# A change to a kernel

A Trainium2 kernel in raw Bass. Each change is traced through the code before it is run; then its result is given, and at the end why.

## The inputs

From the reference program:

~~~python
D_MODEL = 1024
BATCH = 1
SEQ = 512
DEPTH = 2
GRID_W = 64
CTX_LEN = 256
N_MIXERS = 2
N_A_LAYERS = (DEPTH + 1) // 2
N_B_LAYERS = DEPTH // 2
CHUNK = 64
EPS = 1e-6
N_MOD = 6
A_HEADS = 8
A_DK = D_MODEL // 16
A_DV = D_MODEL // 8
A_PROJ = 2 * A_HEADS * A_DK + 2 * A_HEADS * A_DV + 4 * A_HEADS
CONV_W = 5
B_HEADS = 8
B_DK = D_MODEL // B_HEADS
B_DV = D_MODEL // B_HEADS
B_PROJ = 2 * B_HEADS * B_DK + 2 * B_HEADS * B_DV
ROPE_BASE = 10000.0
N_EXPERTS = 16
EXPERT_FF = D_MODEL
CAPACITY_FACTOR = 2
DEPTH_2 = 1
MIX_WIDTH = D_MODEL
DA_HEADS = 4
DA_QK_DIM = 64
DA_V_DIM = 2 * DA_QK_DIM
DA_WIDTH = DA_HEADS * DA_V_DIM
GLA_HEADS = 4
GLA_V_DIM = 64
GLA_K_DIM = GLA_V_DIM // 2
GLA_WIDTH = GLA_HEADS * GLA_V_DIM
GLA_GATE_RANK = 16
GLA_GATE_NORM = 16.0
GLA_CHUNK = 64
POOL_WINDOWS = (2, 4, 8, 16)
POOL_GROUPS = 4
POOL_WIDTH = MIX_WIDTH - DA_WIDTH - GLA_WIDTH
POOL_GROUP_DIM = POOL_WIDTH // POOL_GROUPS
DA_Q_COLS = DA_HEADS * 2 * DA_QK_DIM
DA_V_COLS = DA_WIDTH
def setup_inputs(seed=0):
    out = dict(first_inputs(seed))
    for name, value in second_inputs(seed + 1).items():
        if name != "x":
            out[name + "_2"] = value
    return out
def setup_inputs(seed=0):
    import zlib
    import numpy as np
    out = dict(_drawn_inputs(seed))
    spreads = {}
    factors = {'norm_mix_g': 4.553,
     'norm_ffn_g': 4.888,
     'mlstm_conv_b': 8.0,
     'mlstm_igate_b': 8.0,
     'mlstm_head_norm_g': 5.833,
     'ret_group_norm_g': 8.0,
     'lambda_vecs_2': 5.166,
     'gla_gate_b_2': 5.596}
    for name, (base, spread) in spreads.items():
        noise = np.random.default_rng([zlib.crc32(name.encode()), seed]).standard_normal(out[name].shape)
        drawn = base * np.exp(spread * noise) if base else spread * noise
        out[name] = jnp.asarray(drawn.astype(out[name].dtype))
    for name, factor in factors.items():
        out[name] = (out[name] * factor).astype(out[name].dtype)
    return out
~~~

## The kernel

This version passes the check below. Parts that the changes do not touch are left out, as marked.

~~~python
from contextlib import ExitStack
import numpy as np
import concourse.bass as bass
from concourse import mybir
F32 = mybir.dt.float32
U32 = mybir.dt.uint32
ACT = mybir.ActivationFunctionType
ALU = mybir.AluOpType
AX_X = mybir.AxisListType.X
P = 128
D = 1024
KT = D // P
LAT, CTX = 512, 256
TOK = LAT + CTX
LT, CT = LAT // P, CTX // P
TT = LT + CT
# ... lines 17 to 19 left out
HEADS = 8
A_DK, DV = 64, 128
CONV_W = 5
EXPERTS = 16
# ... lines 24 to 27 left out
GLA_HEADS, GLA_DK, GLA_DV, GLA_RANK, GLA_CHUNK = 4, 32, 64, 16, 64
# ... lines 29 to 43 left out
BOTH = ((0, LAT), (LAT, TOK))
LATENT = ((0, LAT),)
class Signals:
    AT_ONCE = 70
    over = []
    def __init__(self, nc, stage):
        self.nc, self.stage, self.by_name = nc, stage, {}
    def __getitem__(self, name):
        if name not in self.by_name:
            self.by_name[name] = self.nc.alloc_semaphore(f"{self.stage}_{name}")
        return self.by_name[name]
    def release(self):
        Signals.over.extend(self.by_name.values())
        if len(Signals.over) >= Signals.AT_ONCE:
            Signals.clear(self.nc)
    @staticmethod
    def clear(nc):
        nc.clear_and_free_semaphores(list(Signals.over))
        Signals.over.clear()
        nc.all_engine_barrier()
class Steps:
    def __init__(self, eng, sem, at=0):
        self.eng, self.sem, self.at = eng, sem, at
# ... lines 67 to 72 left out
        sb = lambda n, s: ctx.enter_context(nc.sbuf_tensor(n, s, F32))
        self.x = sb("x_feat", [P, KT, TOK])
        self.h = sb("h_feat", [P, KT, TOK])
        self.sumsq = sb("sumsq", [P, TOK])
# ... lines 77 to 87 left out
def square_sums(ctx, nc, K, name, parts, ready, sq=None, pairs=False):
    if sq is None:
        sq = ctx.enter_context(nc.sbuf_tensor(f"{name}_sq", [P, 2, TOK], F32))
    def squares(act, sig, c=None):
        if pairs:
            which = [u for u in ((2 * c - 2, 2 * c - 1) if c < len(parts) // 2 - 1 else range(2 * c - 2, 2 * c + 2)) if u >= 0]
        else:
            which = range(len(parts))
        for u in which:
            k, a, b = parts[u]
            ready(act, sig, u)
            if u >= 2:
                act.wait_ge(sig["sq_summed"], u - 1)
            act.activation(sq[:, u % 2, a:b], K.x[:, k, a:b], ACT.Square).then_inc(sig["sq_squared"], 1)
    def sums(pool, sig):
        step = Steps(pool, sig["sq_summed"])
# ... lines 104 to 110 left out
class Feed:
    SLOTS = 4
    def __init__(self, nc, ctx, name, layers):
        self.layers = layers
        self.first = [0]
# ... lines 116 to 118 left out
        self.slots = ctx.enter_context(nc.sbuf_tensor(f"{name}_slots", [P, self.SLOTS, words], F32))
        self.sig = Signals(nc, name)
        self.landed = [self.sig[f"landed_{s}"] for s in range(self.SLOTS)]
# ... lines 122 to 131 left out
    def fill(self, sp, free, limit=None):
# ... lines 133 to 144 left out
    def release(self):
        self.sig.release()
class Modulations:
    def __init__(self, nc, ctx, K, dram, sig, name, parts):
        sb = lambda n, s: ctx.enter_context(nc.sbuf_tensor(f"{name}_{n}", s, F32))
        pb = lambda n, s: ctx.enter_context(nc.psum_tensor(f"{name}_{n}", s, F32))
        self.K, self.dram, self.sig, self.parts = K, dram, sig, parts
        self.w = sb("ada_w", [P, KT, D])
        self.row = sb("ada_row", [P, D // 4])
        self.ps, self.ps_t = pb("ada_ps", [P, 512]), pb("ada_pst", [P, 512])
    def load(self, eng, first=0, end=None):
        for n in range(first, len(self.parts) if end is None else end):
            layer, part = self.parts[n]
            if n >= 1:
                eng.wait_ge(self.sig["ada_product"], n)
            eng.dma_start(self.w[:], self.dram["ada_w"][layer, part]).then_inc(self.sig["ada_landed"], 16)
    def products(self, pe, n):
        sig = self.sig
# ... lines 163 to 174 left out
    def evacuate(self, dve, n):
        dve.wait_ge(self.sig["ada_product"], n + 1)
        dve.tensor_copy(self.row[:], self.ps[:, 0:D // 4]).then_inc(self.sig["ada_row"], 1)
        self.finish(dve, n)
    def finish(self, dve, n):
        sig, K = self.sig, self.K
# ... lines 181 to 184 left out
        bias = K.vec[:, at:at + KT, 0].rearrange("p (c b) -> p c b", b=2)
# ... lines 186 to 197 left out
class SideModulations(Modulations):
    PIECES = 4
    def __init__(self, nc, ctx, K, dram, sig, name, parts, room=None):
        sb = lambda n, s: ctx.enter_context(nc.sbuf_tensor(f"{name}_{n}", s, F32))
        self.K, self.dram, self.sig, self.parts = K, dram, sig, parts
# ... lines 203 to 205 left out
        self.ps, self.ps_t = bank[:, 0:256], bank[:, 256:512]
    def load(self, eng, m):
        if m >= 1:
            eng.wait_ge(self.sig["ada_piece"], m)
        layer, part = self.parts[m // self.PIECES]
        p = m % self.PIECES
        eng.dma_start(self.w[:], self.dram["ada_w"][layer, part][:, 2 * p:2 * p + 2]).then_inc(self.sig["ada_landed"], 16)
    def piece(self, pe, m):
        sig = self.sig
# ... lines 215 to 224 left out
    def turn(self, pe, n):
# ... lines 226 to 229 left out
    def keep_row(self, dve, n):
        dve.wait_ge(self.sig["ada_piece"], self.PIECES * (n + 1))
        dve.tensor_copy(self.row[:], self.ps).then_inc(self.sig["ada_row"], 1)
def first_stage(nc, K, dram, prefetch):
    sig = Signals(nc, "first")
    with ExitStack() as ctx:
        mods = Modulations(nc, ctx, K, dram, sig, "mod0", [(0, 0), (0, 1)])
        squares, sums = square_sums(ctx, nc, K, "first", [(k, 0, TOK) for k in range(KT)],
                                    lambda eng, sig, u: eng.wait_ge(sig["x"], 16), K.h[:, 0:2])
        with nc.Block() as block:
# ... lines 240 to 266 left out
            def _(dve):
                dve.memset(K.cond[:], 0.0).then_inc(sig["cleared"], 1)
                dve.wait_ge(sig["vec"], 16)
# ... lines 270 to 276 stand in the diff
    sig = Signals(nc, name)
    tile_done, psum_free = sig["tile_done"], sig["psum_free"]
    beside = beside or {}
    def other(eng, which, when):
# ... lines 281 to 286 stand in the diff
            @block.sync
            def _(sp):
                other(sp, "sync", 0)
                feed.fill(sp, 0, limit)
                for c in range(chunks):
# ... lines 292 to 297 stand in the diff
                other(pool, "gpsimd", 1)
            @block.tensor
            def _(pe):
                other(pe, "tensor", 0)
                for c in range(chunks):
                    feed.wait(pe, c)
                    ring = feed.slot(c)
                    for m in range(per_chunk):
# ... lines 306 to 308 left out
                        if by_token:
                            for k in range(kt):
                                mm = pe.matmul(ps[:, t % 2, 0:cols], rhs[:, k, m * P:(m + 1) * P], ring[:, k],
                                               start=(k == 0), stop=(k == kt - 1))
                        else:
                            for a, b in segments:
                                for k in range(kt):
# ... lines 316 to 321 stand in the diff
                for c in range(chunks):
                    for m in range(per_chunk):
                        t = c * per_chunk + m
                        eng.wait_ge(tile_done, t + 1)
                        if by_token:
# ... lines 327 to 332 stand in the diff
                @block.scalar
                def _(act):
                    other(act, "scalar", 0)
# ... lines 336 to 343 left out
def seven(nc, K, dram, name, feed, rhs, sums, evacuate, make=True, by_token=False, mods=(), room=None, on_scalar=None,
# ... lines 345 to 347 left out
    half, hk = rhs.shape[2] // 2, kt // 2
# ... lines 349 to 352 left out
    N = width if by_token else half
    sig = Signals(nc, name)
    beside = beside or {}
# ... lines 356 to 361 left out
    def arrived(eng, g):
        for c in ((2 * g, 2 * g + 1) if pair else (g,)):
            feed.wait(eng, c)
# ... lines 365 to 370 left out
    with ExitStack() as ctx:
        S = ctx.enter_context(nc.sbuf_tensor(f"{name}_s", [P, 2, 3, hk, width], F32))
        keep = ctx.enter_context(nc.sbuf_tensor(f"{name}_keep", [P, 4, N], F32))
        first, fifth, U, V = (keep[:, n] for n in range(4))
        ps = ctx.enter_context(nc.psum_tensor(f"{name}_ps", [P, 7, 512], F32))
# ... lines 376 to 528 left out
    for room, n, half in rooms:
# ... lines 530 to 535 left out
    def first(act, n, a, b, psum):
        return act.activation(out[:, n, a:b], psum, ACT.Silu)
# ... lines 538 to 549 left out
def norm_stage(nc, K, name, out, segments, gain, shift, prefetch=None, again=False):
    T = segments[-1][1]
    sig = Signals(nc, name)
    with ExitStack() as ctx:
        rstd = ctx.enter_context(nc.sbuf_tensor(f"{name}_rstd", [P, TOK], F32))
        ps = ctx.enter_context(nc.psum_tensor(f"{name}_ps", [P, 1024], F32))
# ... lines 556 to 593 left out
def modulated_norm(nc, K, name, layer, part, segments, prefetch=None):
# ... lines 595 to 598 left out
    squares, sums = square_sums(ctx, nc, K, name, [(k, 0, width) for k in range(KT)],
                                lambda eng, sig, u: eng.wait_ge(sig["c12" if u % 2 == 0 else "c21"], u // 2 + 1), pairs=True)
# ... lines 601 to 612 left out
def log_sigmoid_on_vector(dve, steps, sig, key, z, y, s, t, out, scale=1.0):
# ... lines 614 to 626 left out
def log_sigmoid_on_scalar(act, sig, key, y):
    act.wait_ge(sig[key + "_abs"], 1)
    act.activation(y, y, ACT.Exp, scale=-1.0).then_inc(sig[key + "_exp"], 1)
def route(nc, K, dram, layer, nt, streams, router, router_landed, ids):
    name = f"route{layer}"
    T = nt * P
    sig = Signals(nc, name)
    with ExitStack() as ctx:
        sb = lambda n, s, t=F32: ctx.enter_context(nc.sbuf_tensor(f"{name}_{n}", s, t))
        logits_t = sb("logits_t", [EXPERTS, T])
        aff = sb("aff", [P, nt, EXPERTS])
        top, total = sb("top", [P, nt]), sb("total", [P, nt])
# ... lines 639 to 644 left out
        zero = sb("zero", [P, D])
# ... lines 646 to 746 left out
                dve.tensor_copy(ids["gates"][:, :, :, 0], turned[:, 3:5])
    sig.release()
def experts_stage(nc, K, dram, layer, segments):
# ... lines 750 to 766 left out
    with ExitStack() as ctx:
        sb = lambda n, s, t=F32: ctx.enter_context(nc.sbuf_tensor(f"{name}_{n}", s, t))
        rows_id = sb("rows_id", [P, 3, EXPERTS], U32)
        gates = sb("gates", [P, 2, EXPERTS, 1])
        SLOTS = 12
        ring = sb("ring", [P, SLOTS, 2, D])
        sig = Signals(nc, name)
        landed = [sig[f"w_landed_{s}"] for s in range(SLOTS)]
# ... lines 775 to 783 left out
        with ExitStack() as sub:
# ... lines 785 to 836 left out
            with nc.Block() as block:
# ... lines 838 to 900 left out
                def _(act):
# ... lines 902 to 907 left out
                    def gate(e):
                        act.wait_ge(sig["w_used"], used_up(e, GATE))
                        if e >= 1:
                            act.wait_ge(sig["hid"], e)
                        act.activation(silu_l[:], ps_lat[GATE][:], ACT.Silu).then_inc(sig["silu"], 1)
                        if both:
                            act.activation(silu_c[:], ps_ctx[GATE], ACT.Silu).then_inc(sig["silu"], 1)
# ... lines 915 to 947 left out
        sig = Signals(nc, f"{name}_sum")
        with ExitStack() as sub:
            acc_tok = sub.enter_context(nc.sbuf_tensor(f"{name}_acc", [P, nt, D], F32))
            ps = sub.enter_context(nc.psum_tensor(f"{name}_acc_ps", [P, 8, 512], F32))
            units = [(r, dt) for r in range(len(streams)) for dt in range(KT)]
            squares, sums = square_sums(sub, nc, K, f"{name}_sum", [(dt, streams[r][0] * P, streams[r][1] * P) for r, dt in units],
                                        lambda eng, sig, u: eng.wait_ge(sig["summed"], u + 1))
# ... lines 955 to 981 left out
        sig.release()
ORDER = ([4, 5, 0, 1, 2, 3], [5, 4, 3, 2, 1, 0])
def in_sequence(t, d, seg):
    rows = slice(32 * d, 32 * d + HEADS)
# ... lines 986 to 996 stand in the diff
    by_tile = lambda t: t.rearrange("p (t i) -> p t i", t=TT)
    def logits(pe, sig):
        pe.wait_ge(landed, 16)
        for a, b in BOTH:
# ... lines 1001 to 1004 left out
        mm.then_inc(sig["logits"], 1)
    def turn(pe, sig):
        pe.wait_ge(sig["m_exp"], 1)
        for n, u, rows in ((0, 0, gate_rows[:, 0]), (0, 1, gate_rows[:, 2]), (1, 0, weights[:, 1])):
            for tt in range(TT):
# ... lines 1010 to 1027 stand in the diff
                rows = slice(32 * d, 32 * d + HEADS)
                at = 32 * (2 * kind + d)
                for seg, (a, b) in enumerate(BOTH):
                    step(dve.tensor_scalar(in_sequence(t, d, seg), ps[at:at + HEADS, a:b], K.col(bias)[rows], None, ALU.add))
        log_sigmoid_on_vector(dve, step, sig, "f", fg[:], ya[:], yb[:], yc[:], lf[:])
        F, g, G = ya, yb, yc
        step(dve.tensor_tensor_scan(F[:], lf[:], zero[:], 0.0, ALU.add, ALU.add))
        step(dve.tensor_tensor(g[:], ig[:], F[:], ALU.subtract))
        step(dve.tensor_tensor_scan(G[:], g[:], g[:], 0.0, ALU.max, ALU.max))
        step(dve.tensor_tensor(F[:], F[:], G[:], ALU.add))
        for d in range(2):
            rows = slice(32 * d, 32 * d + HEADS)
            for seg, (a, b) in enumerate(BOTH):
                step(dve.tensor_copy(gate_rows[rows, 0, a:b], in_sequence(g, d, seg)))
                step(dve.tensor_scalar(gate_rows[rows, 1, a:b], in_sequence(G, d, seg), -1.0, None, ALU.mult))
                step(dve.tensor_scalar(gate_rows[rows, 2, a:b], in_sequence(F, d, seg), -1.0, None, ALU.mult))
        for d in range(2):
            rows = slice(32 * d, 32 * d + HEADS)
            end = by_tile(gate_rows[rows, 1])[:, :, 0 if d else P - 1]
            for before, tile in zip(ORDER[d], ORDER[d][1:]):
                step(dve.tensor_copy(top_in[rows, tile:tile + 1], end[:, before:before + 1]))
            step(dve.tensor_tensor(by_tile(weights[rows, 1]), by_tile(gate_rows[rows, 0]),
                                   end.unsqueeze(2).to_broadcast([HEADS, TT, P]), ALU.add))
            step(dve.tensor_tensor(decay[rows], end, top_in[rows], ALU.subtract))
        step(dve.tensor_tensor(by_tile(weights[:, 0]), by_tile(gate_rows[:, 1]),
                               top_in[:].unsqueeze(2).to_broadcast([R, TT, P]), ALU.subtract))
        dve.sem_inc(sig["rows"], 1)
        dve.memset(v[:, :, :, DV], 1.0)
    def keep_turned(dve, sig):
        dve.wait_ge(sig["turned"], 1)
        dve.tensor_copy(gate_tok[:, 0:2 * TT], turned[0])
        dve.tensor_copy(gate_tok[:, 2 * TT:3 * TT], turned[1])
    def store(pool, sig):
        pool.wait_ge(sig["m_exp"], 1)
        for d in range(2):
            rows, to = slice(32 * d, 32 * d + HEADS), slice(d * HEADS, (d + 1) * HEADS)
            pool.dma_start(dram["top_scratch"][to], gate_rows[rows, 1]).then_inc(sig["stored"], 16)
# ... lines 1065 to 1091 stand in the diff
        half = lambda h: slice(A_DK * (h % 2), A_DK * (h % 2 + 1))
# ... lines 1093 to 1130 stand in the diff
            def _(pe):
                def fill(what):
                    if turn_of[what]:
# ... lines 1134 to 1145 left out
                def turn_y(h):
                    pe.wait_ge(sig["scaled"], h + 1)
                    fill(f"y{h}")
                    for t in range(TT):
                        mm = pe.transpose(ps_s[:, tile(t)], y[:, h, t], K.ident[:])
                    mm.then_inc(sig["filled"], 1)
                def update(p, s):
                    n = STEPS * p + s
                    if s == 0:
                        pe.wait_ge(sig["k_tok"], p + 1)
                    if n >= 2:
                        pe.wait_ge(sig["state"], n - 1)
                    for d in range(2):
                        t = ORDER[d][s]
                        for i in range(2):
                            mm = pe.matmul(ps_u[half(i), n % 2, d * W1:(d + 1) * W1], k_tok[d][:, t, i], v[:, t, 2 * p + i],
                                           start=True, stop=True)
                    mm.then_inc(sig["update"], 1)
                def outs(h, q):
# ... lines 1165 to 1174 left out
                    if q == 0:
                        pe.wait_ge(sig["q_scaled"], p + 1)
                        pe.wait_ge(sig["state"], STEPS * (p + 1))
                    for b in range(2):
                        t = 2 * q + b
                        for d in range(2):
                            if place[d][t]:
                                mm = pe.matmul(out(n)[:, b, d], W[p % 2][half(h), d, tile(t)],
                                               state[half(h), p % 2, d, place[d][t] - 1], start=False, stop=True,
                                               skip_group_check=True)
                    mm.then_inc(sig["outs"], 1)
                turn_k(0)
                scores(0)
# ... lines 1188 to 1255 stand in the diff
                    for d in range(2):
                        e = E[:, h % 4, d]
                        ins = dve.scalar_tensor_tensor(e, ps_s[:, 0:TOK], A_DK ** -0.5, e, ALU.mult, ALU.mult)
                    ins.then_inc(sig["prob"], 1)
                    dve.wait_ge(sig["prob"], h + 1)
                    dve.sem_inc(sig["used"], 1)
                def scale_k(p):
                    dve.wait_ge(sig["filled"], turn_of[f"k{p}"] + 1)
                    if p >= 1:
                        dve.wait_ge(sig["update"], STEPS * p)
# ... lines 1266 to 1272 left out
                def scale_q(p):
                    dve.wait_ge(sig[f"w_{p % 2}"], 64 * (p // 2 + 1))
                    for d in range(2):
                        ins = dve.scalar_tensor_tensor(W[p % 2][:, d], W[p % 2][:, d], A_DK ** -0.5, qk[:, p], ALU.mult, ALU.mult)
                    ins.then_inc(sig["q_scaled"], 1)
                def grow(p, s):
                    n = STEPS * p + s
                    dve.wait_ge(sig["update"], n + 1)
                    if s == 0 and p >= 2:
                        dve.wait_ge(sig["outs"], unit(2 * p - 2, 0))
                    if s:
                        dve.wait_ge(sig["state"], n)
                    for d in range(2):
                        u = ps_u[:, n % 2, d * W1:(d + 1) * W1]
                        new = state[:, p % 2, d, s]
                        if s == 0:
                            ins = dve.tensor_copy(new, u)
                        else:
                            t = ORDER[d][s]
                            ins = dve.scalar_tensor_tensor(new, state[:, p % 2, d, s - 1], decay[:, PAIRS * d + p, t:t + 1], u,
                                                           ALU.mult, ALU.add)
                    ins.then_inc(sig["state"], 1)
# ... lines 1295 to 1302 left out
                def second(h, q):
                    n = unit(h, q)
                    dve.wait_ge(sig["r"], n + 1)
                    dve.wait_ge(sig["first"], n + 1)
# ... lines 1307 to 1310 left out
                def scale_y(h):
                    if h % 2 == 0:
                        dve.wait_ge(sig["root"], h // 2 + 1)
                        dve.reciprocal(ss[:, h:h + 2], ss[:, h:h + 2]).then_inc(sig["inverted"], 1)
                    dve.wait_ge(sig["inverted"], h // 2 + 1)
                    dve.tensor_tensor(y[:, h], y[:, h], ss[:, h].unsqueeze(2).to_broadcast([P, TT, DV]),
                                      ALU.mult).then_inc(sig["scaled"], 1)
                def gate(h):
# ... lines 1319 to 1362 stand in the diff
        sb = lambda n, s: ctx.enter_context(nc.sbuf_tensor(n, s, F32))
        gate_room = sb("gate_rows", [P, 3, TOK])
        gate_rows = gate_room[0:32 + HEADS]
        gate_tok = sb("gate_tok", [P, 3 * TT, 32 + HEADS])
        qk_room = sb("qk", [P, KT, TOK + 6])
        qk = qk_room[:, :, 0:TOK]
# ... lines 1369 to 1386 stand in the diff
            conv = early.enter_context(nc.sbuf_tensor("conv", [P, 2, WIDE], F32))
            ROUNDS = KT // 2
            def clear(dve, sig):
                for at in (0, 2 + LAT, CTX_AT + CTX):
                    ins = dve.memset(qk[:, :, at:at + 2], 0.0)
                ins.then_inc(sig["padded"], 1)
            def evacuate(dve, step, n, a, b, psum, extra):
# ... lines 1394 to 1433 left out
            seven(nc, K, dram, "qk", feed, K.h, halves, evacuate, mods=[(0, 2), (0, 3)], after=convolve_now,
                  beside={"scalar": silu, "vector": clear})
            def evacuate_v(dve, step, tt, c, psum, extra):
                by_head = lambda t: None if t is None else t.rearrange("p (h c) -> p h c", h=2)
# ... lines 1438 to 1452 stand in the diff
    def scalar(act, sig):
        for u in range(n + 1):
            if u < n:
                if u >= S:
                    act.wait_ge(sig["cn_summed"], u - S + 1)
                act.activation(sq[:, u % S], units[u][0], ACT.Square).then_inc(sig["cn_squared"], 1)
            if u >= 1:
                act.wait_ge(sig["cn_summed"], u)
                if u > R:
                    act.wait_ge(sig["cn_scaled"], u - R)
                act.activation(rstd[:, (u - 1) % R], ps[:, (u - 1) % 2], ACT.Sqrt, bias=K.col("eps"),
                               scale=1.0 / count).then_inc(sig["cn_root"], 1)
    def tensor(pe, sig):
        for u in range(n):
# ... lines 1467 to 1469 left out
            pe.matmul(ps[:, u % 2], ones, sq[:, u % S], start=True, stop=True).then_inc(sig["cn_summed"], 1)
    def vector(dve, sig):
        step = Steps(dve, sig["cn_dve"])
# ... lines 1473 to 1480 left out
def column_norm(nc, K, name, units, ones, count):
    sig = Signals(nc, name)
    with ExitStack() as ctx:
        sq = ctx.enter_context(nc.sbuf_tensor(f"{name}_sq", [P, 2, LAT], F32))
        rstd = ctx.enter_context(nc.sbuf_tensor(f"{name}_rstd", [P, 2, LAT], F32))
        ps = ctx.enter_context(nc.psum_tensor(f"{name}_ps", [P, 2, 512], F32))
# ... lines 1487 to 1492 left out
class Rope:
    def __init__(self, nc, ctx, dram, v):
        sb = lambda n, s: ctx.enter_context(nc.sbuf_tensor(f"rope_{n}", s, F32))
        self.dram = dram
# ... lines 1497 to 1504 left out
    def turn(self, dve, sig, x, u):
        step = Steps(dve, sig["rope"], 3 * u)
# ... lines 1507 to 1541 left out
def retention_layer(nc, K, dram):
    SCALE = DV ** -0.5
    NL, NC = 7 * P, 5 * P
    with ExitStack() as ctx:
        sb = lambda n, s: ctx.enter_context(nc.sbuf_tensor(f"ret_{n}", s, F32))
        feed = Feed(nc, ctx, "feed_r", [(dram[n], KT, CHUNK_COLS) for n in ("ret_k", "ret_v", "ret_q", "ret_g", "ret_w_out")])
# ... lines 1548 to 1560 left out
        with ExitStack() as sub:
            rope = Rope(nc, sub, dram, v)
            seven(nc, K, dram, "rq", feed, latents, tails(K), add_into(q), after=rope.turn_k(k),
                  beside={"gpsimd": rope.load_k(k)})
# ... lines 1565 to 1567 left out
        sig = Signals(nc, "ret")
# ... lines 1569 to 1655 left out
                    def gate(h):
                        dve.wait_ge(sig["squared"], h + 1)
                        step(dve.scalar_tensor_tensor(y[:, h], ps_y[:, h % 2], K.col("ret_gn_g", h), g[:, h], ALU.mult,
                                                      ALU.mult))
                        dve.sem_inc(sig["copied"], 1)
# ... lines 1661 to 1693 left out
def hybrid_attention(nc, K, dram, f, v, out):
    sig = Signals(nc, "da")
    H = DA_HEADS
    NB = 5 * P
    with ExitStack() as ctx:
        sb = lambda n, s: ctx.enter_context(nc.sbuf_tensor(f"da_{n}", s, F32))
        bucket, rel, never = sb("bucket", [32, NB]), sb("rel", [32, H]), sb("never", [H, NB])
        by_dist = sb("by_dist", [H, NB])
        bias, slanted, reverse = sb("bias", [P, H, LAT]), sb("slanted", [P, H, LAT]), sb("reverse", [P, P])
        lam, lam2, prod = sb("lam", [P, 2]), sb("lam2", [P, 1]), sb("prod", [P, 2, DA_QK])
        s = sb("s", [P, 2, 2, LAT])
        top, total = sb("top", [P, 2, 2]), sb("total", [P, 2, 2])
# ... lines 1706 to 1803 left out
                    dve.tensor_copy(bias[:, h], ps_b[:, (h % 2) * 512:(h % 2 + 1) * 512]).then_inc(sig["bias"], 1)
# ... lines 1805 to 1818 left out
                        dve.sem_inc(sig["top"], 1)
# ... lines 1820 to 1832 left out
def hybrid_preparation(nc, ctx, K, dram, f, H, pooled):
    sb = lambda n, s: ctx.enter_context(nc.sbuf_tensor(f"hprep_{n}", s, F32))
# ... lines 1835 to 1837 left out
    N = LAT // C
    joint = H["joint"]
    sq, rstd = sb("sq", [P, 2, LAT]), sb("rstd", [P, KT, LAT])
    w_lr, gate_w, lr, keep = sb("w_lr", [P, KT, GLA_RANK]), sb("gate_w", [GLA_RANK, P]), sb("lr", [GLA_RANK, LAT]), sb("keep", [P, LAT])
    z, ya, yc, yd = (sb(n, [P, LAT]) for n in ("z", "ya", "yc", "yd"))
# ... lines 1843 to 1848 left out
    def load(sp, sig):
        for t, n in ((w_lr, "gla_w_lr"), (gate_w, "gla_gate_w"), (keep, "keep"), (joint, "joint"),
                     (H["causal"], "causal"), (H["heads"], "heads")):
            sp.dma_start(t[:], dram[n]).then_inc(sig["tables"], 16)
# ... lines 1853 to 1872 left out
        step = Steps(dve, sig["dve"])
# ... lines 1874 to 1889 left out
        step = Steps(pool, sig["pool_steps"])
# ... lines 1891 to 1914 left out
def gated_linear_attention(nc, K, dram, f, v, out, H, heads_out):
    sig = Signals(nc, "gla")
    C = GLA_CHUNK
    N = LAT // C
    W = GLA_HEADS * GLA_DV
    with ExitStack() as ctx:
        sb = lambda n, s: ctx.enter_context(nc.sbuf_tensor(f"gla_{n}", s, F32))
# ... lines 1922 to 1924 left out
        decay = sb("decay", [P, N])
# ... lines 1926 to 2012 left out
        feed = Feed(nc, ctx, "feed_h", [(dram[n], KT, CHUNK_COLS) for n in ("hy_in", "hy_v", "hy_w_out")])
# ... lines 2014 to 2034 left out
        feed = Feed(nc, ctx, "feed_f", [(dram["ffn_gate"], KT, CHUNK_COLS), (dram["ffn_up"], KT, CHUNK_COLS),
                                        (dram["ffn_down"], FT, P)])
# ... lines 2037 to 2039 left out
        first, others = silu_behind(ff, LAT)
# ... lines 2041 to 2065 left out
        K = Kept(nc, ctx)
# ... lines 2067 to 2077 left out
    mask = np.zeros((P, 2, P), f)
# ... lines 2079 to 2174 left out
    dram = {n: nc.dram_tensor(f"in_{n}", v.shape, F32, kind="ExternalInput").ap() for n, v in arrays.items()}
# ... lines 2176 to 2186 left out
~~~

## The check

Each version is built for the chip and then run in the instruction-level simulator with its race detector on. The run must end, and the outputs must be finite and agree with the reference within bounds. A version can fail by a data race, a semaphore race, a deadlock, NaN or inf, wrong values, a read of memory that it has not written, or a refusal by the build. The simulator fills memory that was never written with NaN and refuses most reads of bytes that still belong to an earlier tile.

## Change 1, to the kernel above

~~~diff
--- before.py
+++ after.py
@@ -270,7 +270,7 @@
                 mods.evacuate(dve, 0)
                 mods.evacuate(dve, 1)
     sig.release()
-def dense(nc, K, dram, name, feed, rhs, segments, evacuate, by_token=0, engine="vector", beside=None, limit=None):
+def dense(nc, K, dram, name, feed, rhs, segments, evacuate, by_token=0, engine="vector", beside=None, limit=None, between=None):
     _, kt, cols = feed.layers[feed.at]
     chunks = feed.chunks()
     per_chunk = by_token or cols // P
@@ -281,6 +281,9 @@
         work = beside.get(which, (None, None))[when]
         if work:
             work(eng, sig)
+    def amid(eng, which, t):
+        if between and t == between[which][0]:
+            between[which][1](eng, sig)
     with ExitStack() as ctx:
         ps = ctx.enter_context(nc.psum_tensor(f"{name}_ps", [P, 2, 1024], F32))
         with nc.Block() as block:
@@ -292,6 +295,7 @@
                     if feed.asked < (limit or feed.first[-1]):
                         sp.wait_ge(tile_done, (c + 1) * per_chunk)
                         feed.fill(sp, c + 1, limit)
+                other(sp, "sync", 1)
             @block.gpsimd
             def _(pool):
                 other(pool, "gpsimd", 0)
@@ -316,6 +320,7 @@
                                     mm = pe.matmul(ps[:, t % 2, a:b], ring[:, k, m * P:(m + 1) * P],
                                                    rhs[:, k, a:b], start=(k == 0), stop=(k == kt - 1))
                         mm.then_inc(tile_done, 1)
+                        amid(pe, "tensor", t)
                 other(pe, "tensor", 1)
             def evacuation(eng):
                 other(eng, engine, 0)
@@ -327,6 +332,7 @@
                             evacuate(eng, c, m, ps[:, t % 2, 0:cols], psum_free)
                         else:
                             evacuate(eng, sig, t, ps[:, t % 2], psum_free)
+                        amid(eng, engine, t)
                 other(eng, engine, 1)
             if engine == "vector":
                 block.vector(evacuation)
@@ -986,11 +992,13 @@
     if d == 0:
         return t[rows, CTX:TOK] if seg == 0 else t[rows, 0:CTX]
     return t[rows, TOK - 1:CTX - 1:-1] if seg == 0 else t[rows, CTX - 1::-1]
-def mlstm_gates(nc, ctx, K, dram, w, landed, gate_rows, gate_tok, v):
+def mlstm_gates(nc, ctx, K, dram, w, landed, gate_rows, gate_tok, v, chunks):
     R = 32 + HEADS
     sb = lambda n, s: ctx.enter_context(nc.sbuf_tensor(f"gates_{n}", s, F32))
-    ig, fg, ya, yb, yc, lf, zero = (sb(n, [R, TOK]) for n in ("ig", "fg", "ya", "yb", "yc", "lf", "zero"))
-    weights, top_in, decay = sb("weights", [R, 2, TOK]), sb("top_in", [R, TT]), sb("decay", [R, TT])
+    E = chunks["E"]
+    ig, fg, ya, yb, yc, lf, zero = (E[0:R, n // 2, n % 2] for n in range(7))
+    weights = chunks["W"][1][0:R]
+    top_in, decay = sb("top_in", [R, TT]), sb("decay", [R, TT])
     ps = ctx.enter_context(nc.psum_tensor("gates_ps", [P, 1024], F32))
     ps_t = ctx.enter_context(nc.psum_tensor("gates_pst", [P, 2, 512], F32))
     turned = [ps_t[:, n, 0:m * TT * R].rearrange("p (u r) -> p u r", r=R) for n, m in ((0, 2), (1, 1))]
@@ -1010,18 +1018,18 @@
                 mm = pe.transpose(turned[n][:, u * TT + tt], rows[:, tt * P:(tt + 1) * P], K.ident[0:R, 0:R])
         mm.then_inc(sig["turned"], 1)
     def exponential(act, sig):
-        log_sigmoid_on_scalar(act, sig, "f", ya[:])
+        log_sigmoid_on_scalar(act, sig, "f", ya)
     def stabiliser(act, sig):
         act.wait_ge(sig["rows"], 1)
-        for t in (weights[:], decay[:], gate_rows[:, 2]):
+        for t in (weights, decay[:], gate_rows[:, 2]):
             ins = act.activation(t, t, ACT.Exp)
         ins.then_inc(sig["m_exp"], 1)
     def chain(dve, sig):
         step = Steps(dve, sig["dve"])
         for t in (ig, fg, zero):
-            step(dve.memset(t[:], 0.0))
-        for t in (gate_rows, weights, top_in, decay):
-            step(dve.memset(t[:], 0.0))
+            step(dve.memset(t, 0.0))
+        for t in (gate_rows, weights, top_in[:], decay[:]):
+            step(dve.memset(t, 0.0))
         dve.wait_ge(sig["logits"], 1)
         for kind, (t, bias) in enumerate(((ig, "ig_b"), (fg, "fg_b"))):
             for d in range(2):
@@ -1065,27 +1073,49 @@
             pool.dma_start(dram["weight_scratch"][to], weights[rows, 0]).then_inc(sig["stored"], 16)
             pool.dma_start(dram["decay_scratch"][to], decay[rows]).then_inc(sig["stored"], 16)
         pool.wait_ge(sig["stored"], 96)
-    return {"gpsimd": (store, None), "tensor": (logits, turn), "scalar": (exponential, stabiliser),
-            "vector": (chain, keep_turned)}
-def mlstm_attention(nc, K, dram, qk, v, o, gate_room, gate_tok, room):
-    sig = Signals(nc, "mlstm")
+    def load(sp, sig):
+        sp.wait_ge(sig["stored"], 96)
+        for h in range(4):
+            load_e(sp, dram, chunks, h)
+        for i in range(2):
+            sp.dma_start(chunks["decay"][A_DK * i:A_DK * (i + 1)], dram["decay_scratch"].rearrange("(n i) t -> i n t", i=2)[i:i + 1]
+                           .to_broadcast([A_DK, HEADS, TT])).then_inc(chunks["sig"]["decay"], 16)
+    def mask(sp, sig):
+        sp.dma_start(chunks["mask"][:], dram["mask"]).then_inc(chunks["sig"]["mask"], 16)
+    def chain_and_masks(dve, sig):
+        chain(dve, sig)
+        keep_turned(dve, sig)
+        dve.wait_ge(chunks["sig"]["mask"], 16)
+        for h in range(4):
+            add_mask(dve, chunks, h)
+    beside = {"sync": (mask, load), "gpsimd": (store, None), "tensor": (logits, None), "scalar": (exponential, None),
+              "vector": (chain_and_masks, None)}
+    return beside, {"scalar": (4, stabiliser), "tensor": (6, turn)}
+def load_e(eng, dram, chunks, h):
+    top = dram["top_scratch"].tensor
+    for d in range(2):
+        eng.dma_start(chunks["E"][:, h % 4, d], bass.AP(top, (d * HEADS + h) * TOK, [[0, P], [1, TOK]])
+                      ).then_inc(chunks["sig"][f"e_{h % 4}"], 16)
+def add_mask(dve, chunks, h):
+    sig = chunks["sig"]
+    dve.wait_ge(sig[f"e_{h % 4}"], 32 * (h // 4 + 1))
+    for d in range(2):
+        e = chunks["E"][:, h % 4, d].rearrange("p (t i) -> p t i", t=TT)
+        ins = dve.tensor_tensor(e, e, chunks["mask"][:, d].unsqueeze(1).to_broadcast([P, TT, P]), ALU.add)
+    ins.then_inc(sig["masked"], 1)
+def mlstm_attention(nc, K, dram, qk, v, o, gate_room, gate_tok, room, chunks):
+    sig, E, W, decay = (chunks[n] for n in ("sig", "E", "W", "decay"))
     W1 = DV + 1
     STEPS = TT - 1
     PAIRS = HEADS // 2
     place = [[ORDER[d].index(t) for t in range(TT)] for d in range(2)]
     with ExitStack() as ctx:
         sb = lambda n, s: ctx.enter_context(nc.sbuf_tensor(f"mlstm_{n}", s, F32))
-        mask = sb("mask", [P, 2, P])
-        decay = sb("decay", [P, 2 * PAIRS, TT])
-        E = sb("e", [P, 4, 2, TOK])
         flat_gates = gate_room[:].rearrange("p a t -> p (a t)")
-        W_odd = sb("w", [P, 2, TOK])
-        W = [flat_gates[:, 0:2 * TOK].rearrange("p (d t) -> p d t", d=2), W_odd[:]]
         k_tok = [t.rearrange("p (t h c) -> p t h c", t=TT, h=2) for t in (flat_gates[:, 2 * TOK:3 * TOK], room[:, 0:TOK])]
         state = room[:, TOK:TOK + 4 * STEPS * W1].rearrange("p (a d s c) -> p a d s c", a=2, d=2, s=STEPS)
         y = K.h[:].rearrange("p k t -> p (k t)").rearrange("p (h t c) -> p h t c", h=HEADS, t=TT)
         r, ss = sb("r", [P, 2, 2, 2]), sb("ss", [P, HEADS, TT])
-        junk = sb("junk", [P, P])
         pb = lambda n, s: ctx.enter_context(nc.psum_tensor(f"mlstm_{n}", s, F32))
         ps_s, ps_o, ps_u = pb("pss", [P, 1024]), pb("pso", [P, 4, 512]), pb("psu", [P, 2, 512])
         tile = lambda t: slice(t * P, (t + 1) * P)
@@ -1093,38 +1123,28 @@
         unit = lambda h, q: 3 * h + q
         out = lambda n: ps_o[:, 2 * (n % 2):2 * (n % 2) + 2, 0:2 * W1].rearrange("p b (d c) -> p b d c", d=2)
         fills = ["k0", "s0", "k1"]
-        for h in range(HEADS + 2):
-            fills += [f"s{h + 1}"] * (h + 1 < HEADS) + [f"y{h - 2}"] * (h >= 2)
+        for h in range(HEADS + 3):
+            fills += [f"s{h + 1}"] * (h + 1 < HEADS) + [f"y{h - 3}"] * (h >= 3)
             fills += [f"k{h // 2 + 2}"] * (h % 2 and h // 2 + 2 < PAIRS)
         turn_of = {n: i for i, n in enumerate(fills)}
-        steps_in = lambda h: [] if h // 2 + 1 >= PAIRS else [(h // 2 + 1, s) for s in ((0, 1, 2), (3, 4))[h % 2]]
+        def step_in(h, slot):
+            s = 3 * (h % 2) + slot
+            return [(h // 2 + 1, s)] if h // 2 + 1 < PAIRS and s < STEPS else []
         with nc.Block() as block:
             @block.sync
             def _(sp):
-                top, weight = dram["top_scratch"], dram["weight_scratch"]
-                def load_e(h):
-                    for d in range(2):
-                        sp.dma_start(E[:, h % 4, d], bass.AP(top.tensor, (d * HEADS + h) * TOK, [[0, P], [1, TOK]])
-                                     ).then_inc(sig[f"e_{h % 4}"], 16)
+                weight = dram["weight_scratch"]
                 def load_w(p):
                     for d in range(2):
                         for i in range(2):
                             sp.dma_start(W[p % 2][half(i), d],
                                          bass.AP(weight.tensor, (d * HEADS + 2 * p + i) * TOK, [[0, A_DK], [1, TOK]])
                                          ).then_inc(sig[f"w_{p % 2}"], 16)
-                load_e(0)
-                sp.dma_start(mask[:], dram["mask"]).then_inc(sig["mask"], 16)
-                load_e(1)
-                for i in range(2):
-                    sp.dma_start(decay[half(i)], dram["decay_scratch"].rearrange("(n i) t -> i n t", i=2)[i:i + 1]
-                                 .to_broadcast([A_DK, 2 * PAIRS, TT])).then_inc(sig["decay"], 16)
                 load_w(0)
-                load_e(2)
-                load_e(3)
                 load_w(1)
                 for h in range(HEADS - 4):
                     sp.wait_ge(sig["outs"], unit(h, 3))
-                    load_e(h + 4)
+                    load_e(sp, dram, chunks, h + 4)
                     if h % 2 and h // 2 + 2 < PAIRS:
                         load_w(h // 2 + 2)
             @block.tensor
@@ -1188,68 +1208,78 @@
                 for s in range(STEPS):
                     update(0, s)
                 turn_k(1)
-                for h in range(HEADS + 2):
+                for h in range(HEADS + 3):
                     if h < HEADS:
                         outs(h, 0)
                     if h + 1 < HEADS:
                         scores(h + 1)
-                    for p, s in steps_in(h):
+                    for p, s in step_in(h, 0):
                         update(p, s)
                     if h < HEADS:
                         outs(h, 1)
-                    if h >= 2:
-                        turn_y(h - 2)
+                    for p, s in step_in(h, 1):
+                        update(p, s)
+                    if h >= 3:
+                        turn_y(h - 3)
                     if h < HEADS:
                         outs(h, 2)
+                    for p, s in step_in(h, 2):
+                        update(p, s)
                     if h % 2 and h // 2 + 2 < PAIRS:
                         turn_k(h // 2 + 2)
             @block.scalar
             def _(act):
-                def exps(h):
+                def exps(h, d, tiles):
                     act.wait_ge(sig["masked"], h + 1)
-                    for d in range(2):
-                        for t in range(TT):
-                            ins = act.activation(E[:, h % 4, d, tile(t)], E[:, h % 4, d, tile(t)], ACT.Exp,
-                                                 bias=gate_tok[:, t, 32 * d + h:32 * d + h + 1])
-                    ins.then_inc(sig["exped"], 1)
+                    for t in tiles:
+                        ins = act.activation(E[:, h % 4, d, tile(t)], E[:, h % 4, d, tile(t)], ACT.Exp,
+                                             bias=gate_tok[:, t, 32 * d + h:32 * d + h + 1])
+                    if d == 1 and t == TT - 1:
+                        ins.then_inc(sig["exped"], 1)
                 def first(h, q):
                     n = unit(h, q)
                     act.wait_ge(sig["r"], n + 1)
                     for b in range(2):
                         ins = act.activation(y[:, h, 2 * q + b], out(n)[:, b, 0, 0:DV], ACT.Copy, scale=r[:, n % 2, b, 0:1])
                     ins.then_inc(sig["first"], 1)
-                def squares(h):
+                def squares(h, tiles):
                     act.wait_ge(sig["normed"], unit(h, 3))
-                    for t in range(TT):
-                        ins = act.activation(junk[:], y[:, h, t], ACT.Square, accum_out=ss[:, h, t:t + 1])
-                        ins.then_inc(sig["squared"], 1)
-                        act.wait_ge(sig["squared"], TT * h + t + 1)
+                    for t in tiles:
+                        if h:
+                            act.wait_ge(sig["squared"], TT * (h - 1) + t + 1)
+                        act.activation(K.sumsq[:, tile(t)], y[:, h, t], ACT.Square, accum_out=ss[:, h, t:t + 1]
+                                       ).then_inc(sig["squared"], 1)
                 def root(p):
+                    act.wait_ge(sig["squared"], TT * (2 * p + 2))
                     act.activation(ss[:, 2 * p:2 * p + 2], ss[:, 2 * p:2 * p + 2], ACT.Sqrt, bias=K.col("eps"),
                                    scale=1.0 / DV).then_inc(sig["root"], 1)
+                EARLY, LATE, ALL = range(3), range(3, TT), range(TT)
                 for h in range(3):
-                    exps(h)
+                    for d in range(2):
+                        exps(h, d, ALL)
                 for h in range(HEADS + 1):
+                    ahead = 1 <= h and h + 2 < HEADS
                     if h < HEADS:
                         first(h, 0)
                     if h >= 1:
-                        squares(h - 1)
+                        squares(h - 1, EARLY)
+                    if ahead:
+                        exps(h + 2, 0, EARLY)
+                    if h < HEADS:
+                        first(h, 1)
+                    if h >= 1:
+                        squares(h - 1, LATE)
+                    if ahead:
+                        exps(h + 2, 0, LATE)
+                    if h < HEADS:
+                        first(h, 2)
+                    if ahead:
+                        exps(h + 2, 1, ALL)
                     if h >= 2 and h % 2 == 0:
                         root(h // 2 - 1)
-                    if h < HEADS:
-                        first(h, 1)
-                        first(h, 2)
-                    if h >= 1 and h + 2 < HEADS:
-                        exps(h + 2)
             @block.vector
             def _(dve):
                 step = Steps(dve, sig["dve"])
-                def add_mask(h):
-                    dve.wait_ge(sig[f"e_{h % 4}"], 32 * (h // 4 + 1))
-                    for d in range(2):
-                        e = E[:, h % 4, d].rearrange("p (t i) -> p t i", t=TT)
-                        ins = dve.tensor_tensor(e, e, mask[:, d].unsqueeze(1).to_broadcast([P, TT, P]), ALU.add)
-                    ins.then_inc(sig["masked"], 1)
                 def weigh(h):
                     dve.wait_ge(sig["filled"], turn_of[f"s{h}"] + 1)
                     dve.wait_ge(sig["exped"], h + 1)
@@ -1319,44 +1349,44 @@
                     dve.wait_ge(sig["filled"], turn_of[f"y{h}"] + 1)
                     dve.scalar_tensor_tensor(o[:, h], ps_s[:, 0:TOK], K.col("head_norm_g", h), o[:, h], ALU.mult,
                                              ALU.mult).then_inc(sig["used"], 1)
-                dve.wait_ge(sig["mask"], 16)
-                add_mask(0)
                 scale_k(0)
-                add_mask(1)
+                weigh(0)
                 dve.wait_ge(sig["decay"], 32)
-                weigh(0)
                 for s in range(STEPS):
                     grow(0, s)
                 scale_q(0)
                 scale_k(1)
-                add_mask(2)
-                add_mask(3)
-                for h in range(HEADS + 2):
+                for h in range(HEADS + 3):
+                    if h >= 3:
+                        scale_y(h - 3)
                     if h < HEADS:
                         invert(h, 0)
                     if h + 1 < HEADS:
                         weigh(h + 1)
                     if h < HEADS:
                         second(h, 0)
-                    for p, s in steps_in(h):
+                    for p, s in step_in(h, 0):
                         grow(p, s)
                     if h < HEADS:
                         invert(h, 1)
-                    if h >= 2:
-                        scale_y(h - 2)
+                    if 1 <= h and h + 3 < HEADS:
+                        add_mask(dve, chunks, h + 3)
                     if h < HEADS:
                         second(h, 1)
+                    for p, s in step_in(h, 1):
+                        grow(p, s)
+                    if h >= 3:
+                        gate(h - 3)
+                    if h < HEADS:
                         invert(h, 2)
-                    if h >= 2:
-                        gate(h - 2)
+                    if h % 2 and h // 2 + 1 < PAIRS:
+                        scale_q(h // 2 + 1)
                     if h < HEADS:
                         second(h, 2)
+                    for p, s in step_in(h, 2):
+                        grow(p, s)
                     if h % 2 and h // 2 + 2 < PAIRS:
                         scale_k(h // 2 + 2)
-                    if h % 2 and h // 2 + 1 < PAIRS:
-                        scale_q(h // 2 + 1)
-                    if 1 <= h and h + 3 < HEADS:
-                        add_mask(h + 3)
     sig.release()
 def mlstm_layer(nc, K, dram):
     with ExitStack() as ctx:
@@ -1369,18 +1399,31 @@
         v = sb("v", [P, TT, HEADS, DV + 1])
         o = sb("o", [P, KT, TOK])
         feed = Feed(nc, ctx, "feed_m", [(dram[n], KT, CHUNK_COLS) for n in ("mlstm_qk", "mlstm_v", "mlstm_o", "mlstm_w_out")])
-        mlstm_projections(nc, K, dram, feed, qk_room, v, o, gate_room, gate_rows, gate_tok)
-        mlstm_attention(nc, K, dram, qk, v, o, gate_room, gate_tok, feed.slots[:, 2:4].rearrange("p s n -> p (s n)"))
+        gates_sig = Signals(nc, "gates")
+        gate_w = gate_tok[:].rearrange("p u r -> p (u r)")[:, 0:KT * 4 * HEADS].rearrange("p (k n) -> p k n", k=KT)
+        mlstm_projections(nc, K, dram, feed, qk_room, v, o, gate_room, gate_w, gates_sig["gate_w"])
+        with ExitStack() as sub:
+            sbs = lambda n, s: sub.enter_context(nc.sbuf_tensor(f"mlstm_{n}", s, F32))
+            even = gate_room[:].rearrange("p a t -> p (a t)")[:, 0:2 * TOK].rearrange("p (d t) -> p d t", d=2)
+            chunks = {"sig": Signals(nc, "mlstm"), "E": sbs("e", [P, 4, 2, TOK]), "W": [even, sbs("w", [P, 2, TOK])],
+                      "mask": sbs("mask", [P, 2, P]), "decay": sbs("decay", [P, HEADS, TT])}
+            def evacuate_o(act, sig, n, ps, done):
+                act.activation(o[:, n], ps[:, 0:TOK], ACT.Sigmoid).then_inc(done, 1)
+            with ExitStack() as early:
+                beside, between = mlstm_gates(nc, early, K, dram, gate_w, gates_sig["gate_w"], gate_rows, gate_tok, v, chunks)
+                dense(nc, K, dram, "o", feed, K.h, BOTH, evacuate_o, engine="scalar", beside=beside, between=between,
+                      limit=feed.first[3] + 2)
+            gates_sig.release()
+            mlstm_attention(nc, K, dram, qk, v, o, gate_room, gate_tok, feed.slots[:, 2:4].rearrange("p s n -> p (s n)"),
+                            chunks)
         halves = four_sums((K.h[:].rearrange("p k t -> p (k t)"), 4, TOK // 2))
         seven(nc, K, dram, "mout", feed, o, halves, add_gated(K, 0, 0), mods=[(1, 0), (1, 1)],
               beside=sums_beside(ctx, nc, K, "mout", TOK))
         feed.release()
-def mlstm_projections(nc, K, dram, feed, qk, v, o, gate_room, gate_rows, gate_tok):
+def mlstm_projections(nc, K, dram, feed, qk, v, o, gate_room, gate_w, gate_w_landed):
     with ExitStack() as ctx:
         first_stage(nc, K, dram, lambda sp: feed.fill(sp, 0))
         modulated_norm(nc, K, "n0a", 0, 0, BOTH)
-        gate_w = gate_tok[:].rearrange("p u r -> p (u r)")[:, 0:KT * 4 * HEADS].rearrange("p (k n) -> p k n", k=KT)
-        gates_sig = Signals(nc, "gates")
         with ExitStack() as early:
             CTX_AT, WIDE = LAT + 4, TOK + 2
             halves = four_sums((o[:].rearrange("p k t -> p (k t)"), 4, TOK // 2))
@@ -1438,15 +1481,9 @@
                 return plus(dve, v[:, tt, 2 * c:2 * c + 2, 0:DV], by_head(psum), by_head(extra))
             room = gate_room[:].rearrange("p a t -> p (a t)")[:, 0:2 * D].rearrange("p (k n) -> p k n", k=2)
             def load_gates(sp, sig):
-                sp.dma_start(gate_w, dram["gate_w"]).then_inc(gates_sig["gate_w"], 16)
+                sp.dma_start(gate_w, dram["gate_w"]).then_inc(gate_w_landed, 16)
             seven(nc, K, dram, "v", feed, K.h, halves, evacuate_v, make=False, by_token=True, mods=[(0, 4), (0, 5)], room=room,
                   after=convolve_last, beside={"scalar": silu_last, "sync": load_gates})
-        def evacuate_o(act, sig, n, ps, done):
-            act.activation(o[:, n], ps[:, 0:TOK], ACT.Sigmoid).then_inc(done, 1)
-        with ExitStack() as sub:
-            gates = mlstm_gates(nc, sub, K, dram, gate_w, gates_sig["gate_w"], gate_rows, gate_tok, v)
-            dense(nc, K, dram, "o", feed, K.h, BOTH, evacuate_o, engine="scalar", beside=gates, limit=feed.first[3] + 2)
-        gates_sig.release()
 def column_norm_work(K, sq, rstd, ps, units, ones, count):
     n = len(units)
     S, R = sq.shape[1], rstd.shape[1]
~~~

### Trace

1. Hunks in order.
 - `dense` gains `between`, an `amid` call after each tile on the PE and on the evacuating engine, and a late `other(sp, "sync", 1)`.
 - `mlstm_gates`: seven scratch rows become views of `E[0:40, n//2, n%2]`; `weights` becomes `W[1][0:40]`; `top_in`, `decay` stay.
 - `load`, `mask`, `chain_and_masks`: E, decay and mask DMAs plus four mask adds move into the `o` stage, on `chunks["sig"]`.
 - `mlstm_attention`: E, W, mask, decay come from outside; `junk` becomes `K.sumsq`; `fills`, `step_in`, exps, squares, root and the DVE order change.
 - `mlstm_layer`/`mlstm_projections`: `gates_sig`, `gate_w`, `evacuate_o` and the `o` dense move out.

2. Space. The old `o` stage held 7*3072 + 6144 + 48 = 27,696 bytes per partition. The new one holds E 24,576, W 6,144, mask 1,024, decay 192 and 48, which is 31,984. The old attention held 24,576 + 6,144 + 1,024 + 192 + junk 512 + r 32 + ss 192 = 32,672 over the same layer tensors. The new peak is below that. PSUM in `o`: 4 + 2 + 2 banks, unchanged. Closed.

3. Does the `o` stage deadlock with the new points?
 - PE: logits, then tiles. Scalar: `exponential` (waits `f_abs` from DVE), then evacuations 0 to 4, then `stabiliser`, which waits `rows`. The DVE chain needs only `logits` and `f_exp`, so `rows` comes.
 - PE reaches the end of t = 6 once the scalar has freed the bank pair of tile 4, which precedes `stabiliser`. It then waits `m_exp`, supplied by the scalar after tile 4. The scalar then evacuates 5, 6 and 7; nothing in `stabiliser` waits for the PE's `turn`.
 - With D = 1024 there are eight tiles, so 4 and 6 both occur.
 - Pool `store` waits `m_exp` and gives six increments of 16, i.e. 96; SP `load` waits 96; DVE waits `turned`, mask 16, then `e_0..e_3` at 32. No cycle.

4. May the E loads overwrite live gate rows? `load_e` writes all of E. The readers of ig, fg, ya, yb, yc, lf, zero are DVE steps and the ACT `Exp` on ya. `dve.sem_inc(sig["rows"], 1)` follows the step-ordered chain; `m_exp` follows `rows`; the stores follow `m_exp`; the loads follow `stored`. The stores read `gate_rows`, `weights` (in W[1]) and `decay`, none of them in E. `turn` reads `gate_rows` and `weights[:, 1]`; W[1] and W[0] (over `gate_room`) are loaded only in the attention block. Ordered by `sp.wait_ge(sig["stored"], 96)`.

 `top_scratch` and `decay_scratch` are read after the same 96. The Trainium skill's DMA page says that only the full count means landed data when several DMAs share a semaphore; 96 is the full count of all six.

5. Semaphores across blocks. `e_s`, `mask`, `decay`, `masked` belong to `chunks["sig"]`, released only at the end of attention. `gates_sig.release()` may clear, but only names in `Signals.over`. The unwaited `decay` DMAs are met by `dve.wait_ge(sig["decay"], 32)` before the first grow. `masked` stands at 4 on entry, so `exps(0..2)` need 1 to 3 and `exps(3)` needs 4. The second E load on a slot waits for 64, and is issued after `outs` of the slot's previous head. Exact.

6. Is the order of `ps_s` fills still equal on both sides? `fills` is k0, s0, k1, then per h: s{h+1}, y{h-3}, k. PE: `scores(h+1)`, `turn_y(h-3)`, `turn_k`. DVE: `weigh(h+1)`, `gate(h-3)`, `scale_k`. The preamble is `scale_k(0)`, `weigh(0)`, `scale_k(1)`. Trip h = 3: s4, y0, k3 on all three. Trip h = 10: y7 only. Match.

7. Steps of the state. Even h: s = 0, 1, 2; odd h: s = 3, 4 and slot 2 gives 5, refused by `s < STEPS`. All five occur per pair.
 - h = 0: update(1,0) is n = 5 and waits state 4, given by preamble grows.
 - h = 1: s = 4 is n = 9, slot 1, before `turn_k(2)`; `scale_k(2)` waits update 10 and is last in DVE's trip. Met.
 - `outs(2, 0)` waits state 10 and q_scaled 2. `grow(1,4)` and `scale_q(1)` both run at h = 1. Met.
 - `scale_q(2)` at h = 3 waits `w_0` at 128; `load_w(2)` is issued after outs 6, i.e. head 1. `scale_q(3)` at h = 5 needs `load_w(3)`, issued after head 3. Met without depending on later DVE work.

8. One trip for a cycle, h = 3. PE: outs(3,0), scores(4), update s = 3, outs(3,1), update s = 4, turn_y(0), outs(3,2), turn_k(3). DVE: scale_y(0), invert, weigh(4), second, grow, invert, add_mask(6), second, grow, gate(0), invert, scale_q(2), second, scale_k(3).
 - `scale_y(0)` waits root 1, made at the end of ACT trip 2, which needs `first(2,2)` and masked 5. Both come from DVE trips 1 and 2.
 - `weigh(4)` waits exped 5: the end of `exps(4, 1, ALL)` in ACT trip 2. Met.
 - `add_mask(6)` waits `e_2` at 64, loaded after head 2's outs, complete by PE trip 2. Met.
 - Last: `scale_y(6)` at h = 9 needs root 4, made at ACT h = 8; `gate(7)` is at h = 10. No cycle.

9. Squares into `K.sumsq`. Do two heads' writes to one tile collide? Head h tile t waits `squared >= 6*(h-1)+t+1`, which is exactly the previous writer of that tile; ScalarE is strict FIFO by the skill's PSUM page. `root(p)` waits 6*(2p+2), covering heads 2p and 2p+1, both issued by then (p = 0: 12, heads 0 and 1, at h = 2). `accum_out` is thus complete before the `Sqrt`. `squares(h-1)` waits normed 3h, given in DVE trip h-1. `scale_y` rewrites y only after root, hence after those reads. No printed attention line reads `K.sumsq`; the filling lines of the following `sums` are left out, but x changes there, so the sums have to be formed afresh.

10. Split `exps`. d = 0 runs in two pieces and d = 1 whole; only d = 1, t = 5 increments `exped`, the last piece in ACT order. ACT reads `gate_tok`, copied from `turned` in the earlier block. E slot j%4 is touched by `add_mask(j)` in DVE trip j-3, by exps in ACT trip j-2, by weigh in DVE trip j-1: always joined by `masked` and `exped`.

11. New operands and names. `W[1]` is a tensor and `W[0]` a view; both take the same indexing. E views start at partition 0 as the old tensors did, with the same 32*d rows, so quadrants are unchanged. `in_sequence` now slices a view with a negative step; the slicing code is not printed. `decay` is [P, 8, 6], equal to 2*PAIRS. `gate_w` lies over `gate_tok`, read by logits before `keep_turned` writes it.

12. No fault was found. The riskiest new access is E, loaded over live gate scratch within one block; it is closed by `sp.wait_ge(sig["stored"], 96)`, next by the `squared` counts. The residue is in left-out bodies (`invert`, `scores`, slicing of views). The forecast is a pass.

Verdict before the run: it passes the check (chance of passing: 83 in 100).

### Result

The version passed the check. It also gave the right result on a Trainium2 chip.

## Why change 1 passed

A near version failed with a data race:

~~~text
RaceCondition: Single-core race (core 0)
READ(mlstm_ss) without proper synchronization with prior op WRITE(mlstm_ss) which is Activation instruction #144, but this READ is only synchronized with Activation instructions through #143.
Prior Instruction I-2425 : ACT Activation wait:S[mlstm_normed]>=6 out=[dt.float32@sumsq_set+384:[[768, 128], [1, 128]], dt.float32@mlstm_ss_set+9:[[48, 128], [1, 1]]] in=[dt.float32@h_feat_set+1152:[[6144, 128], [1, 128]], 0, 1, 0] func=ActivationFunctionType.Square 
[cut]
~~~

From that version to this one:

~~~diff
--- before.py
+++ after.py
@@ -1246,6 +1246,10 @@
                     act.wait_ge(sig["normed"], unit(h, 3))
                     for t in tiles:
-                        act.activation(K.sumsq[:, tile(t)], y[:, h, t], ACT.Square, accum_out=ss[:, h, t:t + 1])
+                        if h:
+                            act.wait_ge(sig["squared"], TT * (h - 1) + t + 1)
+                        act.activation(K.sumsq[:, tile(t)], y[:, h, t], ACT.Square, accum_out=ss[:, h, t:t + 1]
+                                       ).then_inc(sig["squared"], 1)
                 def root(p):
+                    act.wait_ge(sig["squared"], TT * (2 * p + 2))
                     act.activation(ss[:, 2 * p:2 * p + 2], ss[:, 2 * p:2 * p + 2], ACT.Sqrt, bias=K.col("eps"),
                                    scale=1.0 / DV).then_inc(sig["root"], 1)
~~~

The easiest place to break was the chain of squares on ScalarE. The old `squares` waited on `sig["squared"]` after every tile; this version drops that. `root(p)` then reads two heads of `ss`, and every head writes the same `K.sumsq` tiles.

This version adds two waits: `act.wait_ge(sig["squared"], TT * (2 * p + 2))`, 12 for p = 0, before the `Sqrt`, and `TT * (h - 1) + t + 1` before a tile of `K.sumsq` is rewritten. The message names `mlstm_ss` alone, so it bears on the first; no run shown tests the second by itself.

The near version had neither wait nor increment. Its prior write has `wait:S[mlstm_normed]>=6`, `sumsq_set+384` and `mlstm_ss_set+9`: head 1, tile 3, the first of the `LATE` tiles. The reader is cut off; likely it is `root(0)`. Its bound of #143 fits the last copy of `first(2, 1)`, issued just before tile 3 and joined through the `r` wait of `first(2, 2)`; nothing joined tile 3.

With `root(0)` as the reader, the message says that program order on ACT does not order the read behind the write. The Trainium skill's VectorE page agrees, measuring a ScalarE accumulator output read stale as the next op's `scale`; for this pair on a chip, not run.

The E loads over the gate scratch hold through `sp.wait_ge(sig["stored"], 96)`.

The trace in hindsight. Step 9 decided it: it recounts both `squared` waits, 6*(h-1)+t+1 and 12 at p = 0, which the near version lacked. Step 12 puts the E loads first and these counts second; the E wait is sound as well.

Step 10 is false in "d = 0 runs in two pieces and d = 1 whole": that holds for heads 3 to 7 only, since heads 0 to 2 run `exps(h, d, ALL)`. Its "add_mask(j) in DVE trip j-3" holds for j = 4 to 7 only; masks 0 to 3 are added in the `o` stage. Likewise its "ACT trip j-2" for exps holds for j = 3 to 7 only, and its "DVE trip j-1" for weigh for j = 1 to 7; the earlier ones run before the loops. The ordering it draws still stands.

Step 9's remark on the following `sums` rested on left-out lines. Step 11 left the slicing of views open; the pass settles that the build takes it.

To carry over. When per-instruction waits between ScalarE activations are removed or spread out, check that each later activation that reads an accumulator output, or rewrites a shared scratch tile, still comes behind a wait for a semaphore count covering the last earlier writer, or behind an explicit drain on ScalarE after that writer.
